# A change to a kernel

A Trainium2 kernel in Tile. Each change is traced through the code before it is run; then its result is given, and at the end why.

## The inputs

From the reference program:

~~~python
D_MODEL = 1024
BATCH = 1
SEQ = 2048
DEPTH = 1
DEC_BATCH = 8
DEC_SEQ = 8
PAST_LEN = 4096
PAGE_SIZE = 128
HEAD_DIM = 64
ATT_HEADS = (D_MODEL // 2) // HEAD_DIM
ATT_KV_HEADS = ATT_HEADS // 4
ATT_GROUP = ATT_HEADS // ATT_KV_HEADS
WINDOW = 128
ATT_BLOCK = WINDOW
ROPE_THETA = 10000.0
GLA_HEADS = 4
GLA_DK = (D_MODEL // 4) // GLA_HEADS
GLA_DV = (D_MODEL // 2) // GLA_HEADS
GLA_RANK = 16
GLA_GATE_TEMP = 16.0
GLA_CHUNK = 16
D_FF = 4 * D_MODEL
ATT_WIDTH = ATT_HEADS * HEAD_DIM
KV_WIDTH = ATT_KV_HEADS * HEAD_DIM
GLA_KW = GLA_HEADS * GLA_DK
GLA_VW = GLA_HEADS * GLA_DV
MIX_WIDTH = ATT_WIDTH + GLA_VW
IN_WIDTH = ATT_WIDTH + 2 * KV_WIDTH + 2 * GLA_KW + 2 * GLA_VW + GLA_RANK
EPS = 1e-6
kernel_name = "hymba_swa_sink_gla_sandwich_step"
_drawn_inputs = setup_inputs
def setup_inputs(seed: int = 0) -> dict:
    key = jax.random.key(seed)
    ks = jax.random.split(key, 20)
    nrm = jax.random.normal
    f32 = jnp.float32
    return {
        "x_prompt": nrm(ks[0], (BATCH, SEQ, D_MODEL), f32),
        "x_sample": nrm(ks[1], (DEC_BATCH, DEC_SEQ, D_MODEL), f32),
        "cache_k": nrm(ks[2], (DEPTH, DEC_BATCH, WINDOW, ATT_KV_HEADS, HEAD_DIM), f32),
        "cache_v": nrm(ks[3], (DEPTH, DEC_BATCH, WINDOW, ATT_KV_HEADS, HEAD_DIM), f32),
        "state_gla": nrm(ks[4], (DEPTH, DEC_BATCH, GLA_HEADS, GLA_DK, GLA_DV), f32),
        "w_in": nrm(ks[5], (DEPTH, D_MODEL, IN_WIDTH), f32) * D_MODEL ** -0.5,
        "w_gk2": nrm(ks[6], (DEPTH, GLA_RANK, GLA_KW), f32) * GLA_RANK ** -0.5,
        "b_gk": 0.02 * nrm(ks[7], (DEPTH, GLA_KW), f32),
        "g_gla": 1.0 + 0.05 * nrm(ks[8], (DEPTH, GLA_DV), f32),
        "sinks": 0.5 * nrm(ks[9], (DEPTH, ATT_HEADS), f32),
        "w_out": nrm(ks[10], (DEPTH, MIX_WIDTH, D_MODEL), f32) * MIX_WIDTH ** -0.5,
        "g_mix_pre": 1.0 + 0.05 * nrm(ks[11], (DEPTH, D_MODEL), f32),
        "g_mix_post": 1.0 + 0.05 * nrm(ks[12], (DEPTH, D_MODEL), f32),
        "g_ffn_pre": 1.0 + 0.05 * nrm(ks[13], (DEPTH, D_MODEL), f32),
        "g_ffn_post": 1.0 + 0.05 * nrm(ks[14], (DEPTH, D_MODEL), f32),
        "w_up": nrm(ks[15], (DEPTH, D_MODEL, D_FF), f32) * D_MODEL ** -0.5,
        "w_down": nrm(ks[16], (DEPTH, D_FF, D_MODEL), f32) * D_FF ** -0.5,
    }
def setup_inputs(seed=0):
    import zlib
    import numpy as np
    out = dict(_drawn_inputs(seed))
    spreads = {}
    factors = {'b_gk': 6.329, 'sinks': 8.0}
    for name, (base, spread) in spreads.items():
        noise = np.random.default_rng([zlib.crc32(name.encode()), seed]).standard_normal(out[name].shape)
        drawn = base * np.exp(spread * noise) if base else spread * noise
        out[name] = jnp.asarray(drawn.astype(out[name].dtype))
    for name, factor in factors.items():
        out[name] = (out[name] * factor).astype(out[name].dtype)
    return out
~~~

## The kernel

This version passes the check below. Parts that the changes do not touch are left out, as marked.

~~~python
from collections import deque
from contextlib import ExitStack
from itertools import chain, cycle, islice
import numpy as np
import concourse.bass as bass
import concourse.tile as tile
from concourse import mybir
from concourse.masks import make_identity
from concourse._compat import with_exitstack
F32 = mybir.dt.float32
F32R = mybir.dt.float32r
U8 = mybir.dt.uint8
AF = mybir.ActivationFunctionType
ALU = mybir.AluOpType
AX = mybir.AxisListType
PSUM = bass.MemoryType.PSUM
DRAM = bass.MemoryType.DRAM
P = 128
D = 1024
KT = D // P
T = 2048
NB = T // P
DB, DT = 8, 8
NS = DB * DT
W = 128
HD = 64
PAST = 4096
DFF = 4096
EPS = 1e-6
NTOK = T + NS
NTILE = NB + 1
A_W = 768
A_N = 384
G_W = 1552
G_N = 388
LEVELS = (64, 32, 16, 8, 4, 2, 1)
NL = len(LEVELS)
S_LEVELS = (4, 2, 1)
SL = len(S_LEVELS)
FC = 256
NFC = DFF // FC
HALVES = (((0, 512), (512, 512)), ((1024, 384), (1408, 384), (1792, 320)))
HALF0 = 8
G_EARLY, G_LATE = (3, 0), (1, 2)
A_FILL, A_LEAD, A_SPLIT = (10, 2), 12, (0, 2, 3)
G_FIRST = (0, 1)
G_NEXT = (NB, *range(2, NB))
G_ORDER = (0, 1, 3, 2)
G_FILL = (10, 6, 19, 16, 9, 4, 9, 8, 2)
WO_PARTS = ((), (0, 1, 2), (3, 4, 5), (6, 7))
B_ORDER = tuple(range(HALF0, NTILE)) + tuple(range(HALF0))
# ... lines 52 to 54 left out
    same = (k // seg) == (t // seg)
# ... lines 56 to 69 left out
def _constants():
    f32 = np.float32
    inv = (10000.0 ** (-np.arange(HD // 2) / (HD // 2))).astype(f32)
    pos = np.concatenate([np.arange(T), PAST + np.tile(np.arange(DT), DB), np.zeros(NTILE * P - NTOK)])
# ... lines 74 to 76 left out
    rope = np.ascontiguousarray(tab.reshape(NTILE, P, 2, HD))
# ... lines 78 to 88 left out
    onehot = (np.arange(NS)[:, None] // DT == np.arange(DB)[None, :]).astype(f32)
    rest = [msk.reshape(P, -1), slev, ssuf, smsk.reshape(NS, -1), onehot]
    rest = np.concatenate([np.pad(a, ((0, P - len(a)), (0, 0))) for a in rest], 1)
    sel = (np.arange(4)[:, None] == j[None, :]).astype(f32)
    return {
# ... lines 94 to 96 left out
        "c_dec": np.concatenate([lev, suf], 1),
        "c_rest": rest,
        "c_smask": smask,
    }
def f32(ap):
    return ap.bitcast(F32)
class InOrder:
    def __init__(self, tc, engine):
        self.tc, self.engine, self.last = tc, engine, None
    def __getattr__(self, name):
        call = getattr(self.engine, name)
        def queued(*a, **k):
            ins = call(*a, **k)
            if self.last is not None:
                how = mybir.DependencyInfo(mybir.DependencyClass.NoSync, mybir.DependencyReason.DATA)
                self.tc.add_manual_dep(ins.ins, self.last, how, reason="in order")
            self.last = ins.ins.name
            return ins
        return queued
@with_exitstack
def hybrid_step_kernel(ctx: ExitStack, tc: tile.TileContext, I, O):
# ... lines 118 to 127 left out
    def rows(i):
        return min(P, NTOK - i * P)
    def x_rows(i):
        return xp[i * P : (i + 1) * P, :] if i < NB else xs
    def y_rows(i):
        return yp[i * P : (i + 1) * P, :] if i < NB else ys
    te, ac, dv = (InOrder(tc, engine) for engine in (nc.tensor, nc.scalar, nc.vector))
    def open_pool(name, side="left"):
        return tc.alloc_tile_pool(name=name, bufs=1, side=side, reuse_waits="tile")
    def bank(shape, kind, name):
        return ps.tile(shape, F32, tag=kind, name=name, bufs=1 if kind in "de" else 2)
    turns = {"aabb": 0, "cdce": 0}
    def next_bank(kinds, name):
        turns[kinds] += 1
        return bank([P, 512], kinds[(turns[kinds] - 1) % len(kinds)], name)
    ps = ctx.enter_context(tc.tile_pool(name="ps", bufs=1, space=PSUM))
    cpool = ctx.enter_context(tc.tile_pool(name="cpool", bufs=1))
    dpool = ctx.enter_context(tc.tile_pool(name="dpool", bufs=1, space=DRAM))
    mix_d = [dpool.tile([P, KT, rows(i)], F32, name=f"mix_d{i}") for i in range(NTILE)]
    xt_d = [dpool.tile([P, 2, KT, rows(i)], F32, name=f"xt_d{i}") for i in range(NTILE)]
    xn_d = [dpool.tile([P, 2, KT, rows(i)], F32, name=f"xn_d{i}") if i >= HALF0 else None for i in range(NTILE)]
    new_d = {name: dpool.tile([NS, P], F32, name=f"new_{name}") for name in "kv"}
    x1_d = [dpool.tile([rows(i), D], F32, name=f"x1_d{i}") for i in range(NTILE)]
    ident = cpool.tile([P, P], F32, name="ident")
    make_identity(nc, ident)
    half = cpool.tile([P, 1], F32, name="half")
    nc.vector.memset(half, -0.5)
    rstd_all = cpool.tile([P, NTILE], F32, name="rstd_all")
    def bcast(pool, src, n, name):
        t = pool.tile([P, n], F32, name=name)
        nc.sync.dma_start(t, src.partition_broadcast(P))
        return t
    def rsqrt_mean(pool, out, ssq, n, m, c=1, vector=nc.vector):
        v = pool.tile([P, c], F32, tag="rs_v", name="rs_v", bufs=4)
        vector.tensor_scalar(v[:n], ssq, 1.0 / m, EPS, op0=ALU.mult, op1=ALU.add)
        e = half[:n] if c == 1 else half[:n].to_broadcast([n, c])
        nc.gpsimd.tensor_tensor(out, v[:n], e, op=ALU.pow)
    def split_copy(hi, lo, src):
        nc.scalar.activation(hi, src, AF.Copy)
        nc.vector.tensor_tensor(lo, src, f32(hi), op=ALU.subtract)
    def split_gained(wh, wl, raw, k):
        g = gcol[:, k : k + 1]
        ac.activation(wh, raw, AF.Copy, scale=g)
        dv.scalar_tensor_tensor(wl, raw, g, f32(wh), op0=ALU.mult, op1=ALU.subtract)
    def load_raw(stg, k, c0, n, name, tag="w_raw", bufs=2):
        raw = stg.tile([P, n], F32, tag=tag, name=f"{name}_raw{k}", bufs=bufs)
        nc.sync.dma_start(raw, w_in[k * P : (k + 1) * P, c0 : c0 + n])
        return raw
    def three(ps, lh, ll, rh, rl, first, last, engine=nc.tensor):
        engine.matmul(ps, lh, rh, start=first, stop=False)
        engine.matmul(ps, lh, rl, start=False, stop=False)
        engine.matmul(ps, ll, rh, start=False, stop=last)
    gcol = cpool.tile([P, KT], F32, name="gcol")
    with nc.allow_non_contiguous_dma(reason="a column of gains"):
        nc.sync.dma_start(gcol, I["g_mix_pre"][0].rearrange("(k p) -> p k", p=P))
    gw = {}
    def open_gw(chunks):
        p_ = open_pool(f"g_w{chunks[0]}", "right")
        for c in chunks:
            gw[c] = (p_, *(p_.tile([P, KT, G_N], F32R, tag=f"w{c}{u}", name=f"wg{c}_{u}") for u in range(2)))
        return p_
    def load_gw(c, k, *stage):
        return c, k, load_raw(sp, k, A_W + c * G_N, G_N, f"wg{c}", *stage)
    def split_gw(c, k, raw):
        nc.gpsimd.tensor_tensor(raw, raw, gcol[:, k : k + 1].to_broadcast([P, G_N]), op=ALU.mult)
        ac.activation(gw[c][1][:, k, :], raw, AF.Copy)
        nc.gpsimd.tensor_tensor(gw[c][2][:, k, :], raw, f32(gw[c][1][:, k, :]), op=ALU.subtract)
    w_pools = [open_gw(G_EARLY)]
    wa_pool = open_pool("wa", "right")
    wh = wa_pool.tile([P, KT, A_W], F32R, name="wa_hi")
    wl = wa_pool.tile([P, KT, A_W], F32R, name="wa_lo")
    gp_pool = open_pool("gp")
    kp = open_pool("consts")
    sp = open_pool("a_s")
    gxTs, ropes, xs_in, xTs, proj, qks, rots, heads, vals = {}, {}, {}, {}, {}, {}, {}, {}, {}
    stores = []
    stages = [("s", 3), ("ph", 2), ("pl", 2), ("qh", 2), ("ql", 2), ("mo", 2), ("qk", 2), ("tb", 1)]
    stages = [t for t in stages for _ in range(t[1])]
    def load_x(i):
        xs_in[i] = x = sp.tile([P, D], F32, tag="x", name=f"x_{i}", bufs=2)
        nc.sync.dma_start(x[: rows(i)], x_rows(i))
        ropes[i] = sp.tile([P, 2, HD], F32, tag="rope", name=f"rope_{i}", bufs=4)
        nc.sync.dma_start(ropes[i], I["c_rope"][i])
    def x_half(i, h, kind="d"):
        n = rows(i)
        if h == 0:
            xTs[i] = [sp.tile([P, KT, P], F32R, tag=t, name=f"{t}_{i}", bufs=2) for t in ("xh", "xl")]
        kk = slice(h * 4, h * 4 + 4)
        pt = bank([P, 4, P], kind, f"xT_{i}_{h}")
        for k in range(4):
            te.transpose(pt[:, k, :n], xs_in[i][:n, (h * 4 + k) * P : (h * 4 + k + 1) * P], ident[:n, :n])
        hi, lo = (t[:, kk, :n] for t in xTs[i])
        return (
            lambda: ac.activation(hi, pt[:, :, :n], AF.Copy),
            lambda: dv.tensor_tensor(lo, pt[:, :, :n], f32(hi), op=ALU.subtract),
        )
    def x_norm(i):
        n = rows(i)
        for u in range(2):
            stores.append((xt_d[i][:, u], f32(xTs[i][u][:, :, :n])))
        junk = sp.tile([P, D], mybir.dt.bfloat16, tag="s", name=f"junk_{i}", bufs=3)
        ssq = sp.tile([P, 1], F32, tag="ssq", name=f"ssq_{i}", bufs=2)
        ac.activation(junk[:n], xs_in[i][:n], AF.Square, accum_out=ssq[:n])
        return lambda: rsqrt_mean(sp, rstd_all[:n, i : i + 1], ssq[:n], n, D, vector=dv)
    def store():
        for dst, src in stores:
            nc.sync.dma_start(dst, src)
        stores.clear()
    def project(i, c, kind="a"):
        n = rows(i)
        xh, xl = xTs[i]
        p_ = bank([P, 512], kind, f"proj_{i}_{c}")
        proj[i, c] = p_
        cc = slice(c * A_N, (c + 1) * A_N)
        for k in range(KT):
            for u, (x, w) in enumerate(((xh, wh), (xh, wl), (xl, wh))):
                te.matmul(
                    p_[:n, :A_N], x[:, k, :n], w[:, k, cc], start=k + u == 0, stop=k == KT - 1 and u == 2
                )
                yield
    def scaled(out, i, src):
        ac.activation(out, src, AF.Copy, scale=rstd_all[: rows(i), i : i + 1])
    def take_first(i):
        n = rows(i)
        qks[i] = sp.tile([P, 10, HD], F32, tag="qk", name=f"qk_{i}", bufs=2)
        scaled(qks[i].rearrange("p h d -> p (h d)")[:n, :A_N], i, proj.pop((i, 0))[:n, :A_N])
    def take_rest(i):
        n = rows(i)
        p_ = proj.pop((i, 1))
        w = 640 - A_N
        scaled(qks[i].rearrange("p h d -> p (h d)")[:n, A_N:640], i, p_[:n, :w])
        vps = p_[:n, w:A_N]
        if i == NB:
            vals[i] = vn = sp.tile([NS, P], F32, name="vn")
            scaled(vn, i, vps)
            return lambda: None
        vh = sp.tile([P, P], F32R, tag="vh", name=f"vh_{i}", bufs=4)
        vl = sp.tile([P, P], F32R, tag="vl", name=f"vl_{i}", bufs=4)
        scaled(vh, i, vps)
        if i == NB - 1:
            vo = sp.tile([P, P], F32, tag="kc", name="vo", bufs=1)
            scaled(vo, i, vps)
            stores.append((O["v_win_prompt"][0, 0].rearrange("w h d -> w (h d)"), vo))
        vals[i] = vh, vl
        rs = rstd_all[:n, i : i + 1]
        return lambda: dv.scalar_tensor_tensor(vl, vps, rs, f32(vh), op0=ALU.mult, op1=ALU.subtract)
    def rotate(i):
        n = rows(i)
        qk, rope = qks.pop(i), ropes.pop(i)
        tb = sp.tile([P, 10, HD], F32, tag="tb", name=f"tb_{i}", bufs=1)
        for hf in range(2):
            sin = rope[:n, 1, hf * 32 : hf * 32 + 32].unsqueeze(1).to_broadcast([n, 10, 32])
            nc.gpsimd.tensor_tensor(
                tb[:n, :, hf * 32 : hf * 32 + 32], qk[:n, :, 32 - hf * 32 : 64 - hf * 32], sin, op=ALU.mult
            )
            if hf == 0:
                yield
        cos = rope[:n, 0, :].unsqueeze(1).to_broadcast([n, 10, HD])
        dv.tensor_tensor(qk[:n], qk[:n], cos, op=ALU.mult)
        yield
        rots[i] = rot = sp.tile([P, 5, 2, HD], F32, tag="rot", name=f"rot_{i}", bufs=1)
        dv.tensor_tensor(
            rot[:n, 0:4].rearrange("p j r d -> p r j d"),
            qk[:n, 0:8].rearrange("p (r j) d -> p r j d", r=2),
            tb[:n, 0:8].rearrange("p (r j) d -> p r j d", r=2),
            op=ALU.add,
        )
        nc.gpsimd.tensor_tensor(rot[:n, 4], qk[:n, 8:10], tb[:n, 8:10], op=ALU.add)
        yield
    def heads_T(i):
        n, rot = rows(i), rots.pop(i)
        if i == NB - 1:
            stores.append((O["k_win_prompt"][0, 0].rearrange("w h d -> w (h d)"), rot[:, 4].rearrange("p r d -> p (r d)")))
        if i == NB:
            for name, new in (("k", rot[:, 4].rearrange("p r d -> p (r d)")), ("v", vals[i])):
                stores.append((new_d[name], new[:NS]))
        pq = bank([P, 4, P], "d", f"pq_{i}")
        for j in range(4):
            te.transpose(pq[:, j, :n], rot[:n, j].rearrange("p r d -> p (r d)"), ident[:n, :n])
        pk = bank([P, P], "b", f"pk_{i}")
        te.transpose(pk[:, :n], rot[:n, 4].rearrange("p r d -> p (r d)"), ident[:n, :n])
        yield
        if i == NB:
            qs = sp.tile([P, DB, 4, DT], F32, name="qs")
            ac.activation(qs, pq[:, :, :NS].rearrange("p j (b t) -> p b j t", b=DB), AF.Copy, scale=0.125)
            kns = sp.tile([P, NS], F32, name="kns")
            ac.activation(kns, pk[:, :NS], AF.Copy)
            heads[i] = qs, kns
            yield
            yield
            return
        qh = sp.tile([P, 4, P], F32R, tag="qh", name=f"qh_{i}", bufs=2)
        ql = sp.tile([P, 4, P], F32R, tag="ql", name=f"ql_{i}", bufs=2)
        ac.activation(qh, pq, AF.Copy, scale=-0.125)
        kh = sp.tile([P, 2, P], F32R, tag="kh", name=f"kh_{i}", bufs=2)
        kl = sp.tile([P, 2, P], F32R, tag="kl", name=f"kl_{i}", bufs=2)
        ac.activation(kh[:, 1, :], pk, AF.Copy)
        if i > 0:
            kh0, kl0 = heads[i - 1][2:]
            ac.activation(kh[:, 0, :], f32(kh0[:, 1, :]), AF.Copy)
        yield
        dv.scalar_tensor_tensor(ql, pq, -0.125, f32(qh), op0=ALU.mult, op1=ALU.subtract)
        dv.tensor_tensor(kl[:, 1, :], pk, f32(kh[:, 1, :]), op=ALU.subtract)
        if i > 0:
            dv.tensor_copy(kl[:, 0, :], f32(kl0[:, 1, :]))
        heads[i] = qh, ql, kh, kl
        yield
    def unit(i, r, jj, mo):
        qh, ql, kh, kl = heads[i]
        vs = [vals[i - 1], vals[i]] if i > 0 else [vals[i]]
        nkt = len(vs)
# ... lines 339 to 343 left out
        s = sp.tile([P, 2, nk + 1], F32, tag="s", name=f"s_{u_}", bufs=3)
        nc.gpsimd.tensor_copy(s[:, :, nk : nk + 1], sink[:, h0 : h0 + 2].unsqueeze(2))
        sc = bank([P, 2, nk], "b", f"sc_{u_}")
        for u in range(2):
            j = jj * 2 + u
            te.matmul(sc[:, u, :], qh[rr, j, :], khf[rr], start=True, stop=False)
            te.matmul(sc[:, u, :], qh[rr, j, :], klf[rr], start=False, stop=False)
            te.matmul(sc[:, u, :], ql[rr, j, :], khf[rr], start=False, stop=True)
        yield
        m = sp.tile([P, 2], F32, tag="m", name=f"m_{u_}", bufs=3)
        for u in range(2):
            dv.tensor_tensor_reduce(
                s[:, u, :nk], sc[:, u, :], amask[:, 2 * P - nk :], scale=1.0,
                scalar=sink[:, h0 + u : h0 + u + 1], op0=ALU.add, op1=ALU.min, accum_out=m[:, u : u + 1],
            )
        yield
        den = sp.tile([P, 2], F32, tag="den", name=f"den_{u_}", bufs=3)
        for u in range(2):
            ac.activation(
                s[:, u, :], s[:, u, :], AF.Exp, scale=-1.0, bias=m[:, u : u + 1], accum_out=den[:, u : u + 1]
            )
        yield
        dv.reciprocal(den, den)
        for u in range(2):
            dv.tensor_scalar(s[:, u, :nk], s[:, u, :nk], den[:, u : u + 1], None, op0=ALU.mult)
        yield
        pT = bank([P, nkt, 2, P], "c", f"pT_{u_}")
# ... lines 371 to 374 left out
        ph = sp.tile([P, nkt, 2 * P], F32R, tag="ph", name=f"ph_{u_}", bufs=2)
        pl = sp.tile([P, nkt, 2 * P], F32R, tag="pl", name=f"pl_{u_}", bufs=2)
        pf = pT.rearrange("p k u q -> p k (u q)")
        ac.activation(ph, pf, AF.Copy)
        yield
        dv.tensor_tensor(pl, pf, f32(ph), op=ALU.subtract)
        yield
        av = bank([P, 2 * P], "e", f"av_{u_}")
        for kt, (vh, vl) in enumerate(vs):
            te.matmul(av, vh, ph[:, kt], start=kt == 0, stop=False)
            te.matmul(av, vh, pl[:, kt], start=False, stop=False)
            te.matmul(av, vl, ph[:, kt], start=False, stop=kt == nkt - 1)
        yield
        ac.activation(mo[rr, jj * 2 : jj * 2 + 2].rearrange("p j q -> p (j q)"), av[rr], AF.Copy)
        if (r, jj) == (1, 1):
            stores.append((mix_d[i][:, 0:4, :], mo))
        yield
    def sample_unit(c, r, cached, kcs, mo):
        qs, kns = heads[NB]
        rr = slice(r * HD, (r + 1) * HD)
        if r == 0:
            pc = bank([P, 4, P], "d", f"pc_{c}")
            for b in range(4):
                te.transpose(pc[:, b, :], cached["k", c][:, b, :], ident)
            kcs[c] = sp.tile([P, 4, P], F32, tag="kc", name=f"kc_{c}", bufs=1)
            dv.tensor_copy(kcs[c], pc)
        kc = kcs[c]
        yield
        sc = bank([P, W + NS], "b", f"ssc_{r}_{c}")
        for b4 in range(4):
            b = c * 4 + b4
            lq = qs[rr, b].rearrange("p j t -> p (j t)")
            o_ = slice(b4 * 32, b4 * 32 + 32)
            te.matmul(sc[o_, :W], lq, kc[rr, b4, :], start=True, stop=True)
            te.matmul(sc[o_, W:], lq, kns[rr, :], start=True, stop=True)
        s = sp.tile([P, W + NS], F32, tag="ss", name=f"ss_{r}_{c}", bufs=2)
        m = sp.tile([P, 1], F32, tag="sm", name=f"sm_{r}_{c}", bufs=2)
        yield
        dv.tensor_tensor_reduce(
            s, sc, smask[:, c, :], scale=1.0, scalar=sinkp[:, r : r + 1], op0=ALU.add, op1=ALU.max, accum_out=m
        )
        neg = sp.tile([P, 1], F32, tag="sneg", name=f"sneg_{r}_{c}", bufs=2)
        dv.tensor_scalar(neg, m, -1.0, None, op0=ALU.mult)
        es = sp.tile([P, 1], F32, tag="ses", name=f"ses_{r}_{c}", bufs=2)
        den = sp.tile([P, 1], F32, tag="sden", name=f"sden_{r}_{c}", bufs=2)
        ac.activation(es, sinkp[:, r : r + 1], AF.Exp, bias=neg)
        ac.activation(s, s, AF.Exp, bias=neg, accum_out=den)
        yield
        dv.tensor_tensor(den, den, es, op=ALU.add)
        dv.reciprocal(den, den)
        dv.tensor_scalar(s, s, den, None, op0=ALU.mult)
        yield
        pt = bank([P, 2, P], "c", f"spt_{r}_{c}")
# ... lines 428 to 430 left out
        pc = sp.tile([P, 2, P], F32, tag="spc", name=f"spc_{r}_{c}", bufs=2)
        dv.tensor_copy(pc[:, 0, :], pt[:, 0, :])
        dv.tensor_copy(pc[:NS, 1, :], pt[:NS, 1, :])
        yield
        av = bank([P, P], "e", f"sav_{r}_{c}")
        te.matmul(av, vals[NB], pc[:NS, 1, :], start=True, stop=False)
        for b4 in range(4):
            o_ = slice(b4 * 32, b4 * 32 + 32)
            te.matmul(av[:, o_], cached["v", c][:, b4, :], pc[:, 0, o_], start=False, stop=b4 == 3)
        yield
        dv.tensor_copy(
            mo[rr, :, c * 32 : c * 32 + 32].rearrange("p j (b t) -> p b j t", b=4),
            av[rr].rearrange("p (b j t) -> p b j t", b=4, j=4),
        )
        if (c, r) == (1, 1):
            stores.append((mix_d[NB][:, 0:4, :], mo))
        yield
    def load_T(i, xT):
        for u in range(2):
            nc.sync.dma_start(f32(xT[u][:, :, : rows(i)]), xt_d[i][:, u])
        return xT
    gps, projected = {}, set()
    def projecting(i, xT, chunks, act=nc.scalar):
        n = rows(i)
        for c in chunks:
            p_ = bank([P, 512], "a", f"gproj_{i}_{c}")
            _, wh, wl = gw[c]
            for k in range(KT):
                for u, (x, w) in enumerate(((xT[0], wh), (xT[0], wl), (xT[1], wh))):
# ... lines 460 to 463 left out
            if i not in gps:
                gps[i] = gp_pool.tile([P, G_W], F32, tag="gp", name=f"gp_{i}", bufs=2)
            act.activation(
                gps[i][:n, c * G_N : (c + 1) * G_N], p_[:n, :G_N], AF.Copy, scale=rstd_all[:n, i : i + 1]
            )
            projected.add((i, c))
    def load_cache(name, c):
        t = sp.tile([P, 4, P], F32, tag=f"cache_{name}", name=f"c{name}_{c}", bufs=1)
        nc.sync.dma_start(t, I[f"cache_{name}"][0, c * 4 : c * 4 + 4].rearrange("b w h d -> w b (h d)"))
        return t
    def load_consts():
        raw = [gp_pool.tile([P, G_W], F32, tag="gp", name=f"c_raw{u}", bufs=2) for u in range(2)]
        nc.sync.dma_start(raw[0][:, : (NL + 2) * P], I["c_dec"])
        nc.sync.dma_start(raw[1][:, : I["c_rest"].shape[1]], I["c_rest"])
        dec = kp.tile([P, (NL + 2) * P], F32R, name="c_dec")
        nc.vector.tensor_copy(dec, raw[0][:, : (NL + 2) * P])
        at = [0]
        def part(n, shape, dtype):
            t = kp.tile([n, *shape], dtype, name=f"c_{at[0]}")
            w = int(np.prod(shape))
            src = raw[1][:n, at[0] : at[0] + w]
            nc.vector.tensor_copy(t.rearrange("p a b -> p (a b)") if len(shape) > 1 else t, src)
            at[0] += w
            return t
# ... lines 488 to 492 left out
        dmsk = kp.tile([P, P], U8, name="dmsk")
        nc.vector.tensor_copy(dmsk, ident)
        wgk = kp.tile([17, 256], F32, name="wgk")
# ... lines 496 to 499 left out
    amask = sp.tile([P, 2 * P], F32, name="amask")
    smask = sp.tile([P, 2, W + NS], F32, name="smask")
    sinkp = sp.tile([P, 2], F32, name="sinkp")
    def run(products, n=None):
        deque(products if n is None else islice(products, n), 0)
    def start():
        nonlocal sink
        raws = {}
        def raw(c, k):
            tag, bufs = stages[(c * KT + k) % len(stages)]
            raws[c, k] = load_raw(sp, k, c * A_N, A_N, f"wa{c}", tag, bufs)
        def split(c, k):
            cc = slice(c * A_N, (c + 1) * A_N)
            split_gained(wh[:, k, cc], wl[:, k, cc], raws[c, k], k)
        def split_x(i, h, kind="d"):
            for part in x_half(i, h, kind):
                part()
        load_x(0)
        for k in range(4):
            raw(0, k)
        load_x(1)
        for k in range(4, KT):
            raw(0, k)
        first = [project(i, 0) for i in range(2)]
        split_x(0, 0, "c")
        for k in range(2):
            split(0, k)
        split_x(0, 1, "c")
        for k in range(2, 4):
            split(0, k)
        run(first[0], 6)
        split_x(1, 0)
        for k in range(4, 6):
            split(0, k)
        run(first[0], 6)
        split_x(1, 1, "e")
        for k in range(6, KT):
            split(0, k)
        norms = [x_norm(i) for i in range(2)]
        run(first[0])
        run(first[1], 12)
        for k in range(KT):
            raw(1, k)
            split(1, k)
            if k == 3:
                for norm in norms:
                    norm()
                take_first(0)
        run(first[1])
        nc.sync.dma_start(amask, I["c_amask"])
        sink = bcast(sp, I["sinks"][0], 8, "sink")
        dv.tensor_scalar(sink, sink, -1.0, None, op0=ALU.mult)
        sel = sp.tile([4, P], F32, tag="kc", name="sel", bufs=1)
        nc.sync.dma_start(sel, I["c_sel"])
        sinkj = sp.tile([4, 2], F32, name="sinkj")
        with nc.allow_non_contiguous_dma(reason="a few sinks"):
            nc.sync.dma_start(sinkj, I["sinks"][0].rearrange("(r j) -> j r", r=2))
        load_x(2)
        run(project(0, 1, "b"))
        second = project(1, 1, "b")
        take_first(1)
        rest = take_rest(0)
        run(second, 4)
        x2 = x_half(2, 0)
        x2[0]()
        turn = rotate(0)
        next(turn)
        next(turn)
        x2[1]()
        rest()
        run(second, 8)
        x2 = x_half(2, 1)
        x2[0]()
        run(turn)
        x2[1]()
        norm = x_norm(2)
        load_x(3)
        store()
        run(second)
        run(heads_T(0))
        norm()
        take_rest(1)()
        pj = bank([P, 2], "e", "pj")
        te.matmul(pj, sel, sinkj, start=True, stop=True)
        ac.activation(sinkp, pj, AF.Copy)
        run(fill, A_LEAD)
    def split_some(n):
        for _ in range(min(n, len(weights))):
            c, k, raw, stage = weights.popleft()
            split_gw(c, k, raw)
            if stage and late:
                weights.append((*load_gw(*late.popleft(), *stage), stage))
    early, late = (deque((c, k) for c in cs for k in range(KT)) for cs in (G_EARLY, G_LATE))
    weights = deque()
    fill = chain.from_iterable(project(i, c) for i in range(2, NTILE) for c in range(2))
    sink = None
    start()
    behind = iter(())
    kcs, cached = {}, {}
    def units():
        for i in range(NB):
            mo = sp.tile([P, 4, P], F32, tag="mo", name=f"mo_{i}", bufs=2)
            for u in range(4):
                yield unit(i, u // 2, u % 2, mo)
        mo = sp.tile([P, 4, NS], F32, name="mo_s")
        for c in range(2):
            for r in range(2):
                yield sample_unit(c, r, cached, kcs, mo)
    queue = units()
    now = next(queue)
    next(now)
    for i in range(NB):
        if i + 4 < NTILE:
            load_x(i + 4)
        if i == NB - 1:
            wa_pool.release()
            w_pools.append(open_gw(G_LATE))
            for n in range(4):
                stage = ("w_raw", 2) if n % 2 else ("x", 2)
# ... lines 619 to 628 left out
        if i >= NB - 2:
            t = i - NB + 2
            gxTs[t] = load_T(t, [sp.tile([P, KT, P], F32R, tag=x, name=f"g{x}_{t}", bufs=2) for x in ("xh", "xl")])
            fill = chain(fill, projecting(t, gxTs[t], G_EARLY, ac))
        new = i + 3 < NTILE
        turn = rotate(i + 1)
        for u in range(4):
            ahead = next(queue)
            next(now)
            next(behind, None)
            next(now)
            if u == 1 and i + 2 < NTILE:
                take_first(i + 2)
            elif u == 3 and i + 2 < NTILE:
                rest = take_rest(i + 2)
            if u == 2 and new:
                norm = x_norm(i + 3)
            run(fill, A_FILL[0])
            next(behind, None)
            next(behind, None)
            if u < 2 and new:
                hi, lo = x_half(i + 3, u)
                hi()
            elif u == 2:
                steps = heads_T(i + 1)
                next(steps)
                next(steps)
            run(fill, A_FILL[1])
            if u < 2:
                next(turn)
            elif u == 3:
                next(steps)
# ... lines 661 to 665 left out
            if u == 1:
                next(turn)
            elif u == 3:
                if new:
                    norm()
                if i + 2 < NTILE:
                    rest()
            if u in A_SPLIT or i == NB - 1:
                split_some(1)
            next(now)
            behind, now = now, ahead
    store()
    fill = chain(fill, *(projecting(t, gxTs[t], G_LATE, ac) for t in G_FIRST))
    for n in range(4):
        ahead = next(queue, None)
        next(now)
        next(behind)
        if n == 0:
            cached["k", 1] = load_cache("k", 1)
        run(fill, 10)
        next(now)
        next(behind)
        next(behind)
        if n == 2:
            cached["v", 1] = load_cache("v", 1)
        split_some(4)
        run(fill, 14)
        next(now)
        if ahead:
            next(ahead)
        next(now)
        behind, now = now, ahead
    split_some(16)
    run(behind)
    store()
    run(fill)
    for name in "kv":
        win = O[f"{name}_win_sample"][0].rearrange("b w h d -> b w (h d)")
        nc.sync.dma_start(win[:, : W - DT], I[f"cache_{name}"][0][:, DT:].rearrange("b w h d -> b w (h d)"))
        nc.sync.dma_start(win[:, W - DT :], new_d[name].rearrange("(b t) d -> b t d", b=DB))
    sp.release()
    sp = open_pool("g_s")
    def places(name, shape, n=1, kind=F32):
        return cycle([sp.tile(shape, kind, name=f"{name}{u}") for u in range(n)])
    S = [sp.tile([P, 2, 2 * P], F32, name=f"S{u}") for u in range(2)]
    glrT = [sp.tile([32, P], F32, name=f"glrT{u}") for u in range(2)]
    AT = sp.tile([P, 4, P], F32, name="AT")
    kds = places("kd", [P, 256], 2)
    ogs, mos = places("og", [P, 4, P]), places("mo", [P, 4, P])
    XK = sp.tile([P, 2, NL, P], F32, name="XK")
    XQ = sp.tile([P, 2, NL, 2, P // 2], F32, name="XQ")
    sgs, prs = places("sg", [P, 512]), places("pr", [P, 256])
    qds = places("qd", [P, 2, P], 2)
    decs = places("dec", [P, 2, NL + 1, P])
    qks = places("qk", [P, 2, 2, P], 2)
    zts, lhs, lls = places("zt", [P, 256], 2), places("lh", [P, 256], 2, F32R), places("ll", [P, 256], 2, F32R)
    def x_place(name, shape=(P, KT, P), kind=F32R):
        return [sp.tile(list(shape), kind, tag=f"gx{u}", name=f"gx{u}_{name}", bufs=2) for u in range(2)]
    x_first = x_place(G_NEXT[0])
    gp_s = sp.tile([P, G_W], F32, name="gp_s")
    s0_place = sp.tile([P, DB, P], F32, name="s0")
    s_dec = sp.tile([P, 2, SL + 1, NS], F32, name="s_dec")
    s_kd = sp.tile([NS, 256], F32, name="s_kd")
    s_xk = sp.tile([P, 2, SL, NS], F32, name="s_xk")
    s_xq = sp.tile([P, 2, SL, 2, NS // 2], F32, name="s_xq")
    s_qd = sp.tile([P, 2, 2, NS], F32, name="s_qd")
    s_at = sp.tile([NS, 4, NS], F32, name="s_at")
    s_oT = sp.tile([P, 4, NS], F32, name="s_oT")
    s_qk = sp.tile([P, 2, 2, NS], F32, name="s_qk")
    s_sg = sp.tile([NS, 512], F32, name="s_sg")
    s_kx = sp.tile([NS, 2, P], F32, name="s_kx")
    for u in range(2):
        nc.vector.memset(glrT[u], 1.0)
        nc.vector.memset(S[u], 0.0)
    nc.gpsimd.memset(XQ, 0.0)
    nc.gpsimd.memset(XK, 0.0)
    nc.gpsimd.memset(AT, 0.0)
    for t in (s_xk, s_xq, s_qd, s_at):
        nc.gpsimd.memset(t, 0.0)
    def decays(i, gp, n, kind="d"):
        assert {(i, c) for c in range(4)} <= projected or i < NB
        gt = glrT[i % 2]
        pg = bank([P, P], kind, f"pg_{i}")
        te.transpose(pg[:16, :n], gp[:n, 1536:1552], ident[:n, :n])
        nc.scalar.activation(gt[:16, :n], pg[:16, :n], AF.Copy)
        yield G_FILL[1], True
        z = bank([P, 256], kind, f"z_{i}")
        te.matmul(z[:n], gt[:17, :n], wgk, start=True, stop=True)
        t = next(zts)
# ... lines 755 to 762 left out
    def gate(i, gp, n):
        gr = gp[:n, 1024:1536]
        t = next(sgs) if n == P else s_sg
        nc.scalar.activation(t[:n], gr, AF.Abs)
        nc.scalar.activation(t[:n], t[:n], AF.Exp, scale=-1.0)
        nc.scalar.activation(t[:n], t[:n], AF.Ln, bias=1.0)
        nc.vector.scalar_tensor_tensor(t[:n], gr, 0.0, t[:n], op0=ALU.min, op1=ALU.subtract)
        nc.scalar.activation(t[:n], t[:n], AF.Exp)
        nc.gpsimd.tensor_tensor(t[:n], t[:n], gr, op=ALU.mult)
        t4 = t[:n].rearrange("p (h d) -> p h d", h=4)
        nc.gpsimd.tensor_tensor(t4, t4, ggla[:n].unsqueeze(1).to_broadcast([n, 4, P]), op=ALU.mult)
        return t
    def qk_T(i, gp, n, kind="d"):
        pt = bank([P, 2, 2, n], kind, f"gqk_{i}")
        for g in range(2):
            for a in range(2):
                src = gp[:n, (1 - a) * 256 + g * P : (1 - a) * 256 + (g + 1) * P]
                te.transpose(pt[:, g, a, :], src, ident[:n, :n])
        qk = next(qks) if n == P else s_qk
        nc.vector.tensor_copy(qk[:, :, 0, :], pt[:, :, 0, :])
        nc.scalar.activation(qk[:, :, 1, :], pt[:, :, 1, :], AF.Copy, scale=0.125)
        return qk
    def halves(t, b):
        v = t.rearrange("p g (m s b) -> p s g m b", s=2, b=b)
        return v[:, 0], v[:, 1]
    def leveled(xk, xq, dec, qk, l, b, n):
        dl, dr = halves(dec[:, :, l, :], b)
        nc.vector.tensor_tensor(halves(xk[:, :, l, :n], b)[0], dl, halves(qk[:, :, 0, :], b)[0], op=ALU.mult)
        qr = halves(qk[:, :, 1, :], b)[1]
        for r in range(2):
            rr = slice(r * HD, (r + 1) * HD)
            nc.vector.tensor_tensor(
                xq[rr, :, l, r, : n // 2].rearrange("p g (m b) -> p g m b", b=b), dr[rr], qr[rr], op=ALU.mult
            )
    def put_level(at, gm, mk, b, n):
        dst = halves(at, b)[1]
        m = mk.rearrange("p (m b) -> p m b", b=b).unsqueeze(1).to_broadcast([n, 4, n // (2 * b), b])
        nc.vector.copy_predicated(dst, m, gm.rearrange("p h (m b) -> p h m b", b=b))
    def put_diagonal(i, at, gp, n):
        pr = next(prs)
        nc.vector.scalar_tensor_tensor(pr[:n], gp[:n, 0:256], 0.125, gp[:n, 256:512], op0=ALU.mult, op1=ALU.mult)
        dg = sp.tile([P, 4], F32, tag="dg", name=f"dg_{i}", bufs=2)
        nc.vector.tensor_reduce(dg[:n], pr[:n].rearrange("p (h d) -> p h d", h=4), op=ALU.add, axis=AX.X)
        nc.vector.copy_predicated(
            at, dmsk[:n, :n].unsqueeze(1).to_broadcast([n, 4, n]), dg[:n].unsqueeze(2).to_broadcast([n, 4, n])
        )
    def finish_out(i, og_src, sg, n, kind):
        ssq = sp.tile([P, 4], F32, tag="ossq", name=f"ossq_{i}", bufs=2)
        junk = sp.tile([P, P], mybir.dt.bfloat16, tag="ojunk", name=f"ojunk_{i}", bufs=1)
        for h in range(4):
            nc.scalar.activation(junk[:n], og_src(h), AF.Square, accum_out=ssq[:n, h : h + 1])
        rs = sp.tile([P, 4], F32, tag="ors", name=f"ors_{i}", bufs=2)
# ... lines 815 to 821 left out
        yield G_FILL[3], True
        pt = bank([P, 4, P], kind, f"ogT_{i}")
        for h in range(4):
            te.transpose(pt[:, h, :n], og[:n, h, :], ident[:n, :n])
# ... lines 826 to 829 left out
        else:
            mo = next(mos)
            nc.scalar.activation(mo[:, :, :n], pt[:, :, :n], AF.Copy)
            nc.sync.dma_start(mix_d[i][:, 4:8, :], mo[:, :, :n])
    def prelude(i, gp, og=iter(())):
        assert {(i, 0), (i, 1)} <= projected
        next(og, None)
        qk = qk_T(i, gp, P)
        yield G_FILL[0], True
        assert (i, 3) in projected
        lh, ll = yield from decays(i, gp, P)
        deque(og, 0)
        pre[i] = lh, ll, qk
        yield G_FILL[2], True
    def gla(i, gp):
        lh, ll, qk = pre.pop(i)
        dec = next(decs)
        decf = dec.rearrange("p g l t -> p g (l t)")
# ... lines 848 to 861 left out
        ex = nc.scalar.activation(kd, e_, AF.Exp, scale=1.0 / 16)
        nc.gpsimd.tensor_tensor(kd, kd, gp[:, 256:512], op=ALU.mult)
        with tc.issue_after(ex.ins):
            sg = gate(i, gp, P)
        at = AT
        put_diagonal(i, at, gp, P)
        for l, b in enumerate(LEVELS):
            leveled(XK, XQ, dec, qk, l, b, P)
        qd = next(qds)
        nc.vector.tensor_tensor(qd, qk[:, :, 1, :], dec[:, :, NL, :], op=ALU.mult)
        for l0 in range(0, NL, 2):
            yield G_FILL[6], True
# ... lines 874 to 914 left out
    def gla_sample(gp):
# ... lines 916 to 922 left out
        yield
        qk = qk_T(i, gp, NS, "b")
        yield
        for g in range(2):
# ... lines 927 to 985 left out
    def load_mix(i):
        n = rows(i)
        p_, c = gw[G_ORDER[0]][0], G_ORDER[0]
        m = p_.tile([P, 3, KT, P], F32R, tag=f"w{c}{i % 2}", name=f"mt_{i}")
        ks = KT // 2 if i == NB - 1 else KT
        nc.sync.dma_start(f32(m[:, 0, :ks, :n]), mix_d[i][:, :ks])
        split_copy(m[:, 1, :ks, :n], m[:, 2, :ks, :n], f32(m[:, 0, :ks, :n]))
        parts = [[m[:, u, k, :n] for k in range(ks)] for u in (1, 2)]
        if i == NB - 1:
            for t, late in zip(parts, late_mix):
                t.extend(late[:, h, :] for h in range(4))
        return parts
    def out_projecting(te, i, banks):
        n = rows(i)
        mh, ml = mixes.pop(i, None) or load_mix(i)
        for c in range(2):
            p_ = next_bank("aabb", f"out_{i}_{c}")
            cc = slice(c * 512, (c + 1) * 512)
            for k in range(KT):
                for u, (x, w) in enumerate(((mh, wo[k][0]), (mh, wo[k][1]), (ml, wo[k][0]))):
                    te.matmul(p_[:n], x[k], w[:, cc], start=k + u == 0, stop=k == KT - 1 and u == 2)
                    yield
            banks.append(p_)
    def out_proj(i):
        banks = []
        for _ in out_projecting(nc.tensor, i, banks):
            pass
        return banks
    def load_wo(ks, c):
        parts = [gw[c][0].tile([P, 3, D], F32R, tag=f"w{c}{u}", name=f"wo{u}_{c}") for u in range(2)]
# ... lines 1016 to 1030 left out
        for i, after in zip(G_NEXT, (*G_NEXT[1:], None)):
# ... lines 1032 to 1048 left out
        for i, after in zip(B_ORDER, B_ORDER[2:4]):
# ... lines 1050 to 1056 left out
    fill = products()
# ... lines 1058 to 1075 left out
    hT = [hp.tile([P, KT * (NTOK - HALF0 * P)], F32R, name=f"hT{u}") for u in range(2)]
    f_pre = open_pool("f_pre")
    sp = open_pool("o_s")
    gpost = bcast(sp, I["g_mix_post"][0], D, "gpost")
    gpre = bcast(sp, I["g_ffn_pre"][0], D, "gpre")
    def block_T(u, b0, bn, t0):
        return hT[u][:, (b0 - t0) * KT : (b0 - t0 + bn) * KT].rearrange("p (k t) -> p k t", k=KT)
    def load_x(i):
        x = sp.tile([P, D], F32, tag="x", name=f"bx_{i}", bufs=2)
        return x, nc.sync.dma_start(x[: rows(i)], x_rows(i))
# ... lines 1086 to 1090 left out
    def residual(i, banks):
        n = rows(i)
        x = res_x.pop(i, None) or load_x(i)[0]
        ssq = sp.tile([P, 5], F32, tag="ssq", name=f"bssq_{i}", bufs=2)
        junk = sp.tile([P, D], mybir.dt.bfloat16, tag="junk", name=f"bjunk_{i}", bufs=1)
# ... lines 1096 to 1101 left out
        x1 = sp.tile([P, D], F32, tag="x1", name=f"x1_{i}", bufs=2)
# ... lines 1103 to 1116 left out
        else:
            dst = [
                sp.tile([P, KT, P], F32R, tag=f"xo{u}", name=f"xo{u}_{i}", bufs=1)[:, :, :n] for u in range(2)
# ... lines 1120 to 1130 left out
    def load_ffn(stg, hf, fc):
        parts = ring.setdefault((hf, fc), [])
        for which in range(2):
            for m in range(2):
                if len(parts) <= 2 * which + m:
                    load_part(stg, hf, fc, which, m)
        return parts
    def load_part(stg, hf, fc, which, m, tag="wraw"):
        c0 = fc * FC + m * P
        raw = stg.tile([P, D], F32, tag=tag, name=f"wr{which}_{hf}_{fc}_{m}", bufs=2)
# ... lines 1141 to 1147 left out
        pair = [
            home.tile([P, D], F32R, tag=f"w{which}{m}{fc % 2}{u}", name=f"w{which}{u}_{hf}_{fc}_{m}", bufs=1)
# ... lines 1150 to 1165 left out
    sp = open_pool("f_s")
    gpost = bcast(sp, I["g_ffn_post"][0], D, "gfpost")
    def finish(i, fi):
        n = rows(i)
        x1 = sp.tile([P, D], F32, tag="x1", name=f"fx1_{i}", bufs=1)
        nc.sync.dma_start(x1[:n], x1_d[i])
        junk = sp.tile([P, D], mybir.dt.bfloat16, tag="junk", name=f"fjunk_{i}", bufs=1)
        ssq = sp.tile([P, 1], F32, tag="fssq", name=f"fssq_{i}", bufs=2)
        nc.scalar.activation(junk[:n], fi[:n], AF.Square, accum_out=ssq[:n])
        rs = sp.tile([P, 1], F32, tag="frs", name=f"frs_{i}", bufs=2)
        rsqrt_mean(sp, rs[:n], ssq[:n], n, D)
        nc.vector.scalar_tensor_tensor(fi[:n], fi[:n], rs[:n], gpost[:n], op0=ALU.mult, op1=ALU.mult)
        nc.gpsimd.tensor_tensor(fi[:n], fi[:n], x1[:n], op=ALU.add)
        nc.sync.dma_start(y_rows(i), fi[:n])
    def freed(slot, name):
        which, m, u = slot // 4, slot // 2 % 2, slot % 2
        home = f_pre if slot < 2 else wp
        return f32(home.tile([P, D], F32R, tag=f"w{which}{m}0{u}", name=name, bufs=1))
    def finish_half(i, fi, c):
        n, dd = rows(i), slice(c * 512, (c + 1) * 512)
        if c == 0:
            ssq = sp.tile([P, 4], F32, tag="lssq", name=f"lssq_{i}", bufs=2)
            ending[i] += (freed(4 + i % 3, f"fg_{i}"), ssq)
        _, fg, ssq = ending[i]
        junk = sp.tile([P, D], mybir.dt.bfloat16, tag="junk", name=f"ljunk_{i}_{c}", bufs=1)
# ... lines 1191 to 1197 left out
    def finish_rest(i):
        n = rows(i)
        x1, fg, ssq = ending.pop(i)
        nc.vector.scalar_tensor_tensor(fg[:n], fg[:n], ssq[:n, 3:4], x1[:n], op0=ALU.mult, op1=ALU.add)
        nc.sync.dma_start(y_rows(i), fg[:n])
    ending = {}
    def load_half(hf):
        blocks = HALVES[hf]
        for b0, bn in blocks:
            for i in range(b0 // P, (b0 + bn + P - 1) // P):
                for u in range(2):
                    q = slice(i * P - b0, i * P - b0 + rows(i))
                    nc.sync.dma_start(f32(block_T(u, b0, bn, blocks[0][0])[:, :, q]), xn_d[i][:, u])
    def up(hf, fc, b0, bn):
# ... lines 1212 to 1214 left out
        for m in range(2):
# ... lines 1216 to 1221 left out
            s2 = sp.tile([P, 512], F32, tag="s2", name=f"s2_{fc}_{b0}_{m}", bufs=2)
            nc.scalar.activation(s2[:, :bn], p_[:, :bn], AF.Relu)
            nc.scalar.activation(s2[:, :bn], s2[:, :bn], AF.Square)
            sh = sp.tile([P, 512], F32R, tag="sh", name=f"sh_{fc}_{b0}_{m}", bufs=4)
            sl = sp.tile([P, 512], F32R, tag="sl", name=f"sl_{fc}_{b0}_{m}", bufs=4)
# ... lines 1227 to 1231 left out
    def down(hf, fc, b0, bn, sq, parts):
        tiles = range(b0 // P, (b0 + bn + P - 1) // P)
# ... lines 1234 to 1237 left out
        for i in tiles:
            n = rows(i)
            q = slice(i * P - b0, i * P - b0 + n)
            if fc == 0:
                f[i] = sp.tile([P, D], F32, tag="f", name=f"f_{i}", bufs=9)
# ... lines 1243 to 1257 left out
    behind = None
# ... lines 1259 to 1274 left out
_INS = ["x_prompt", "x_sample", "cache_k", "cache_v", "state_gla", "w_in", "w_gk2", "b_gk", "g_gla", "sinks",
        "w_out", "g_mix_pre", "g_mix_post", "g_ffn_pre", "g_ffn_post", "w_up", "w_down"]
_OUTS = [
# ... lines 1278 to 1286 left out
def kernel(**inputs):
# ... lines 1288 to 1292 left out
    for name, a in {**given, **_constants()}.items():
        arrays[f"in_{name}"] = a
        ins[name] = nc.dram_tensor(f"in_{name}", a.shape, mybir.dt.from_np(a.dtype), kind="ExternalInput").ap()
    for name, shape in _OUTS:
        outs[name] = nc.dram_tensor(f"out_{name}", shape, F32, kind="ExternalOutput").ap()
# ... lines 1298 to 1302 left out
~~~

## The check

Each version is built for the chip and then run in the instruction-level simulator with its race detector on. The run must end, and the outputs must be finite and agree with the reference within bounds. A version can fail by a data race, a semaphore race, a deadlock, NaN or inf, wrong values, a read of memory that it has not written, or a refusal by the build. The simulator fills memory that was never written with NaN and refuses most reads of bytes that still belong to an earlier tile. Tile gives a tile its slot at its first write; tiles of one tag take their slots in the order in which the code first writes them, while other ready work may be reordered; a deadlock over slots is found when the kernel is built.

## Change 1, to the kernel above

~~~diff
--- before.py
+++ after.py
@@ -189,6 +189,9 @@
     def load_gw(c, k, *stage):
         return c, k, load_raw(sp, k, A_W + c * G_N, G_N, f"wg{c}", *stage)
     def split_gw(c, k, raw):
+        if c in G_LATE:
+            split_gained(gw[c][1][:, k, :], gw[c][2][:, k, :], raw, k)
+            return
         nc.gpsimd.tensor_tensor(raw, raw, gcol[:, k : k + 1].to_broadcast([P, G_N]), op=ALU.mult)
         ac.activation(gw[c][1][:, k, :], raw, AF.Copy)
         nc.gpsimd.tensor_tensor(gw[c][2][:, k, :], raw, f32(gw[c][1][:, k, :]), op=ALU.subtract)
@@ -286,7 +289,7 @@
         dv.tensor_tensor(qk[:n], qk[:n], cos, op=ALU.mult)
         yield
         rots[i] = rot = sp.tile([P, 5, 2, HD], F32, tag="rot", name=f"rot_{i}", bufs=1)
-        dv.tensor_tensor(
+        nc.gpsimd.tensor_tensor(
             rot[:n, 0:4].rearrange("p j r d -> p r j d"),
             qk[:n, 0:8].rearrange("p (r j) d -> p r j d", r=2),
             tb[:n, 0:8].rearrange("p (r j) d -> p r j d", r=2),
@@ -520,6 +523,8 @@
         load_x(1)
         for k in range(4, KT):
             raw(0, k)
+        for k in range(KT):
+            raw(1, k)
         first = [project(i, 0) for i in range(2)]
         split_x(0, 0, "c")
         for k in range(2):
@@ -539,7 +544,6 @@
         run(first[0])
         run(first[1], 12)
         for k in range(KT):
-            raw(1, k)
             split(1, k)
             if k == 3:
                 for norm in norms:
~~~

### Trace

1. The diff, hunk by hunk.
   - `split_gw`: chunks in `G_LATE` = (1, 2) now go through `split_gained`, which uses `ac` and `dv`. It touches `gw[c][1]`, `gw[c][2]`, `raw` and `gcol`.
   - `rotate`: the add into `rot[:n, 0:4]` moves from `dv` to `nc.gpsimd`. It touches `rot`, `qk` and `tb`.
   - `start`, first place: eight `raw(1, k)` loads are issued right after the `raw(0, k)` loads. They touch the pool tags of `stages`.
   - `start`, second place: `raw(1, k)` leaves the loop that runs `split(1, k)`.

2. Does the late weight split compute the same thing from legal operands? `ac.activation(wh, raw, AF.Copy, scale=g)` gives the rounded product and `dv.scalar_tensor_tensor(wl, raw, g, f32(wh), op0=ALU.mult, op1=ALU.subtract)` gives the rest. `g` is `gcol[:, k : k + 1]`, a [P, 1] SBUF operand that the opening DMA fills. `raw` is [P, 388], as is each `gw` slice. No PSUM is involved. `raw` stays unscaled, but nothing later in `split_some` reads it after popping it. The old path scaled once and the new one scales once, so no gain is lost or doubled.

3. Is the moved add legal on GpSimd, and is it ordered? `rot`, `qk` and `tb` are all `sp` tiles in SBUF, so the ban on PSUM in the Trainium skill's PSUM page is not met. `qk` is last written by `dv.tensor_tensor(qk[:n], qk[:n], cos, ...)`, and `tb` by the two GpSimd multiplies. These are tracked tiles, so Tile places the waits. The neighbour `nc.gpsimd.tensor_tensor(rot[:n, 4], ...)` writes a disjoint part. `dv` simply loses one link of its `InOrder` chain. This closes.

4. Which slots do the moved loads take? `stages` expands to 3 + 2·6 + 1 = 16 entries: s at 0-2, ph 3-4, pl 5-6, qh 7-8, ql 9-10, mo 11-12, qk 13-14, tb 15. Index `c * KT + k` for c = 1 gives k0 qh, k1 and k2 ql, k3 and k4 mo, k5 and k6 qk, k7 tb. All sixteen loads therefore get slots at once with no reuse among themselves. The loads alone cannot block each other.

5. Who else takes these tags before the c = 1 splits end? `x_norm` takes `s` for `junk_0` and `junk_1`. The `s` slots are held by `raw(0, 0..2)`, whose splits are written earlier on both engines, so they come free. `take_first(0)` runs at `k == 3` and takes `qks[0]` with `tag="qk"`, `bufs=2`. That tag is shared with `raw(1, 5)` and `raw(1, 6)`.

6. How did the old order fit three tiles in two `qk` slots? Old first writes ran `qk_0` (k = 3), raw5 (k = 5), raw6 (k = 6). `qk_0` held one slot. raw5 took the other, `split(1, 5)` released it, and raw6 then took that one. Nothing waited on `qk_0`, so the old count resolves.

7. What happens in the new order? First writes on tag `qk` are now raw5, raw6, `qk_0`. Both slots are filled by the DMAs before `qk_0`, so `qk_0` needs one of them released. raw5 is released only after `split(1, 5)` has read it through `ac.activation(wh, raw, ...)` and the `dv` subtract. raw6 needs `split(1, 6)`.

8. Can `split(1, 5)` run ahead of `take_first(0)`? The loop gives the `ac` order: splits (1,0) to (1,3), then `scaled(qks[i]...)` of `take_first(0)`, then splits (1,4), (1,5), (1,6). `scaled` calls `ac.activation`, and `split_gained` calls `ac.activation`. `InOrder` adds `self.tc.add_manual_dep(ins.ins, self.last, how, reason="in order")` to every such call, so the scheduler may not reorder them.
   - `qk_0` waits for the release of raw5 or raw6.
   - Those releases wait for `split(1, 5)` or `split(1, 6)` on `ac`.
   - Both splits wait in the `ac` chain for the write of `qk_0`.

   The cycle is closed. A third slot does not exist, since both users of the tag state 2. `qk_0` also cannot go ahead of the raws, because tiles of one tag are first written in code order.

9. The remaining tags, briefly. raw7 holds the single `tb` slot until `split(1, 7)`; `tb_0` is first written in `rotate(0)`, after the loop. `qh`, `ql` and `mo` are next taken in `heads_T(0)` and `units()`, also after the loop. None of these adds a second cycle.

10. The two engine moves read as sound. The hoisted loads close a slot cycle on tag `qk` through the fixed `ac` order, and it does not depend on timing. The forecast is a deadlock over slots, found when the kernel is built, before any data fault could arise.

Verdict before the run: it deadlocks (chance of passing: 3 in 100).

### Result

The version deadlocked.

~~~text
DeadlockException: Deadlock detected!
Tile qk_0_306 (needed by I-307, InstActivation from kernel.py::109) is waiting for a slot of tag 'qk' of pool 'a_s' (bufs=2); all of that tag's slots are held by wa1_raw5_194, wa1_raw6_196.
Tile x_4_482 (needed by I-483, InstDMACopy from kernel.py::211) is waiting for a slot of tag 'x' of pool 'a_s' (bufs=2); all of that tag's slots are held by x_2_336, x_3_411.
Tile rope_4_484 (needed by I-485, InstDMACopy from kernel.py::213) is waiting for a slot of tag 'rope' of pool 'a_s' (bufs=4); all of that tag's slots are held by rope_0_162, rope_1_174, rope_2_338, rope_3_413.
Tile wg3_raw2_1467 (needed by I-1468, InstDMACopy from kernel.py::174) is waiting for a slot of tag 'w_raw' of pool 'a_s' (bufs=2); all of that tag's slots are held by wg3_raw0_1206, wg3_raw1_1208.
Tile ck_1_4560 (needed by I-4561, InstDMACopy from kernel.py::475) is waiting for a slot of tag 'cache_k' of pool 'a_s' (bufs=1); all of that tag's slots are held by ck_0_3572.
Tile cv_1_4747 (needed by I-4748, InstDMACopy from kernel.py::475) is waiting for a slot of tag 'cache_v' of pool 'a_s' (bufs=1); all of that tag's slots are held by cv_0_3574.
If the tiles on a line above must be live at the same time, raise bufs= for their tag or give some of them another tag.
  line 1302, in kernel: with tile.TileContext(nc) as tc:
~~~

## Trying a fix

Steps 7 and 8 found this fault: qk_0_306 waits in 'qk' (bufs=2) behind wa1_raw5_194 and wa1_raw6_196. One of the three tiles must come later, so only raw(1, 6) returns to its old place, after take_first(0) and before its own split.

~~~diff
--- before.py
+++ after.py
@@ -525,5 +525,6 @@
             raw(0, k)
         for k in range(KT):
-            raw(1, k)
+            if k != 6:
+                raw(1, k)
         first = [project(i, 0) for i in range(2)]
         split_x(0, 0, "c")
@@ -545,4 +546,6 @@
         run(first[1], 12)
         for k in range(KT):
+            if k == 6:
+                raw(1, k)
             split(1, k)
             if k == 3:
~~~

The first writes on 'qk' become raw5, qk_0, raw6. The first two take the two slots, and raw6 waits only for split(1, 5), which precedes split(1, 6) in both ordered chains. No tag grows, and the other seven early loads stay. The remaining risk is a fault hidden behind the first one, in the moved add of rotate or in the late weight splits on ac and dv; both read as ordered by the tracked tiles. Chance of passing: 88 in 100.

The patched version passed the check.

The run confirms that the cycle is gone and that the new late split and the moved add pass together; neither was tested alone, and the patched version was not run on a chip. The patch cures the fault for the check. It gives up only the early load of `raw(1, 6)`. By the code, `take_first(0)` moved behind the `split(1, k)` loop would also do; returning `raw(1, 5)` instead would not. Neither of these two was run.

## Why change 1 failed

The rule comes from how Tile gives out slots: tiles of one tag take theirs in the order in which the code first writes them. A tile that finds the slots full needs a release that can run before its own first write, and `InOrder` forbids that when the releasing instruction stands later on the same engine.

Before the change, `raw(1, k)` stood just before `split(1, k)`, so `take_first(0)` had its slot at `k == 3`, ahead of `raw(1, 5)` and `raw(1, 6)`, the two loads on its tag.

On a chip. The build stops while the instructions are being ordered, so no program exists and nothing reaches a chip.

The trace in hindsight. The forecast was right. Step 8 decided it: it set the `ac` order against the slot order of step 7, and both hold. The stop during the build left the values of the new `split_gained` branch and of the GpSimd add into `rot` untested in the failing version. The patched version keeps both and passes, which bears out steps 2 and 3 for the check. It also shows that the other waiting tiles in the message were no separate faults, since nothing on their tags was changed.

To carry over. When loads staged in borrowed pool tags are hoisted above a loop, list every other tile of those tags first written between the new place of the loads and the old one. For each that finds the slots full, check that some slot can be freed by instructions that do not wait for that tile's own first write, be it through an engine kept in code order, through data or through another slot.
